# A change to a kernel

A Trainium2 kernel in raw Bass. Each change is traced through the code before it is run; then its result is given, and at the end why.

## The inputs

From the reference program:

~~~python
D_MODEL = 1024
BATCH = 1
SEQ = 128
DEPTH = 4
DEC_BATCH = 1
DEC_SEQ = 128
PAST_LEN = 128
GRID_W = 64
N_MIXERS = 3
N_POOL_LAYERS = (DEPTH + 2) // 3
N_ATTN_LAYERS = (DEPTH + 1) // 3
N_FOURIER_LAYERS = DEPTH // 3
POOL_WINDOWS = (2, 4, 8, 16)
POOL_GROUPS = 4
POOL_CH = D_MODEL // POOL_GROUPS
HEAD_DIM = 64
N_HEADS = D_MODEL // HEAD_DIM
WIN_ROWS = 8
WIN_COLS = 16
FOURIER_GROUPS = 4
N_EXPERTS = 16
N_EXPERT_GROUPS = 4
EXPERTS_PER_GROUP = N_EXPERTS // N_EXPERT_GROUPS
TOP_K = 2
D_EXPERT = 512
EPS = 1e-6
ATTN_SCALE = HEAD_DIM ** -0.5
kernel_name = 'hybrid_pool_natten_fourier_moe_dit_step'
_drawn_inputs = setup_inputs
def setup_inputs(seed: int = 0) -> dict:
    key = jax.random.key(seed)
    kk = jax.random.split(key, 24)
    D = D_MODEL
    def nrm(k, shape, s):
        return jax.random.normal(k, shape, jnp.float32) * s
    return {
        'x_prompt': nrm(kk[0], (BATCH, SEQ, D), 1.0),
        'x_sample': nrm(kk[1], (DEC_BATCH, DEC_SEQ, D), 1.0),
        'cache_k': nrm(kk[2], (DEC_BATCH, N_ATTN_LAYERS, PAST_LEN, N_HEADS, HEAD_DIM), 1.0),
        'cache_v': nrm(kk[3], (DEC_BATCH, N_ATTN_LAYERS, PAST_LEN, N_HEADS, HEAD_DIM), 1.0),
        'c': nrm(kk[4], (DEC_BATCH, D), 1.0),
        'c_ctx': nrm(kk[5], (D,), 1.0),
        'ada_w': nrm(kk[6], (DEPTH, D, 6 * D), 0.5 * D ** -0.5),
        'ada_b': nrm(kk[7], (DEPTH, 6 * D), 0.01),
        'norm1_g': 1.0 + nrm(kk[8], (DEPTH, D), 0.1),
        'norm2_g': 1.0 + nrm(kk[9], (DEPTH, D), 0.1),
        'pool_w': nrm(kk[10], (N_POOL_LAYERS, POOL_GROUPS, POOL_CH, POOL_CH), POOL_CH ** -0.5),
        'pool_scale': 1.0 + nrm(kk[11], (N_POOL_LAYERS, D), 0.1),
        'attn_wqkv': nrm(kk[12], (N_ATTN_LAYERS, D, 3 * D), D ** -0.5),
        'attn_wo': nrm(kk[13], (N_ATTN_LAYERS, D, D), D ** -0.5),
        'attn_rpb': nrm(kk[14], (N_ATTN_LAYERS, N_HEADS, 2 * WIN_ROWS - 1, 2 * WIN_COLS - 1), 0.1),
        'fourier_w': nrm(kk[15], (N_FOURIER_LAYERS, D, D), D ** -0.5),
        'router_w': nrm(kk[16], (D, N_EXPERTS), D ** -0.5),
        'router_b': nrm(kk[17], (N_EXPERTS,), 0.01),
        'moe_w_gate': nrm(kk[18], (DEPTH, N_EXPERTS, D, D_EXPERT), D ** -0.5),
        'moe_w_up': nrm(kk[19], (DEPTH, N_EXPERTS, D, D_EXPERT), D ** -0.5),
        'moe_w_down': nrm(kk[20], (DEPTH, N_EXPERTS, D_EXPERT, D), D_EXPERT ** -0.5),
        'final_norm_g': 1.0 + nrm(kk[21], (D,), 0.1),
    }
def setup_inputs(seed=0):
    import zlib
    import numpy as np
    out = dict(_drawn_inputs(seed))
    spreads = {}
    factors = {}
    for name, (base, spread) in spreads.items():
        noise = np.random.default_rng([zlib.crc32(name.encode()), seed]).standard_normal(out[name].shape)
        drawn = base * np.exp(spread * noise) if base else spread * noise
        out[name] = __import__('jax').numpy.asarray(drawn.astype(out[name].dtype))
    for name, factor in factors.items():
        out[name] = (out[name] * factor).astype(out[name].dtype)
    return out
~~~

## The kernel

This version passes the check below. Parts that the changes do not touch are left out, as marked.

~~~python
from contextlib import ExitStack
import numpy as np
import concourse.bass as bass
from concourse import mybir
F32 = mybir.dt.float32
F32R = mybir.dt.float32r
I32 = mybir.dt.int32
ALU = mybir.AluOpType
ACT = mybir.ActivationFunctionType
AX_X = mybir.AxisListType.X
P = 128
D = 1024
DB = D // P
SEQ = 128
NSEQ = 2
T = NSEQ * SEQ
DEPTH = 4
HEADS = 16
HD = 64
PAIRS = HEADS // 2
E = 16
GROUP = 4
NG = E // GROUP
# ... lines 24 to 26 left out
MAX_ROUNDS = T // SLOTS
# ... lines 28 to 33 left out
HALF = D // 2
RING = 12
UNIT = 2048
THIRDS = 3
# ... lines 38 to 51 left out
GROUP_UNITS = [
    (kind, e, h)
    for block, e in (("gu", 0), ("gu", 1), ("dn", 0), ("gu", 2), ("dn", 1), ("gu", 3), ("dn", 2), ("dn", 3))
    for kind, h in ([("gate", 0), ("up", 0), ("gate", 1), ("up", 1)] if block == "gu" else [("dn", 0), ("dn", 1)])
# ... lines 56 to 58 left out
LAYER_UNITS = NG * NU
UNIT_AT, EXPERTS_AT, FIRST_OF_LAYER = {}, [], []
_n = 0
for _l in range(DEPTH):
    FIRST_OF_LAYER.append(_n)
    for _u in BEFORE_EXPERTS[_l]:
        UNIT_AT[_u] = _n
        _n += 1
    EXPERTS_AT.append(_n)
# ... lines 68 to 73 stand in the diff
GATE_BANKS = [[(0, 1, 2), (0, 1, 1)], [(0, 1, 6), (0, 1, 7)], [(0, 1, 2), (0, 1, 2)], [(0, 1, 2), (0, 1, 2)]]
SQUARES = [2, 8, 3, 4, 3, 4, 3, 8, 3]
SQUARES_BY = [sum(SQUARES[:n + 1]) for n in range(2 * DEPTH + 1)]
PIECES = [1, 4, 2, 2, 2, 2, 2, 4, 2]
# ... lines 78 to 81 left out
VALS = NSEQ * NG + NSEQ
def host_constants():
    i = np.arange(P)
    base = np.zeros((P, C_END), np.float32)
# ... lines 86 to 96 left out
    j = np.arange(GROUP)
    base[:, C_BEFORE:C_BEFORE + 16] = (j[None, :] < j[:, None]).reshape(1, 16)
    base[:, C_THRESH:C_THRESH + 4 * VALS] = np.concatenate([np.tile(j - 1, NSEQ * NG), np.tile(j - 2, NSEQ)])[None, :]
    base[:, C_PARTS:C_PARTS + E] = i[:, None] % 32 == np.arange(E)[None, :]
    pool = np.zeros((P, 4, P), np.float32)
    for g, win in enumerate((2, 4, 8, 16)):
        lo = np.clip(i - win // 2, 0, SEQ)
        hi = np.clip(i - win // 2 + win, 0, SEQ)
# ... lines 105 to 113 left out
    wn = 2 * np.pi * np.outer(i, i) / SEQ
    four[:, 0:P] = np.cos(wn) / np.sqrt(SEQ)
    four[:, P:2 * P] = -np.sin(wn) / np.sqrt(SEQ)
# ... lines 117 to 125 left out
def build(nc, x_prompt, x_sample, cache_k, cache_v, c, c_ctx, ada_w, ada_b, norm1_g, norm2_g, pool_w,
# ... lines 127 to 130 left out
    with ctx:
        def sb(name, shape, dt=F32, stack=ctx):
            return stack.enter_context(nc.sbuf_tensor(name, shape, dt))
        def sem(name):
            return ctx.enter_context(nc.semaphore(name))
# ... lines 136 to 157 left out
        posx = sb("posx", [P, MAX_ROUNDS * NG + 1, NSEQ, GROUP])
        gx = sb("gx", [P, NG, NSEQ, GROUP])
        rounds = sb("rounds", [P, DEPTH], I32)
        r_sc = sb("r_sc", [P, NSEQ, E])
        r_val = sb("r_val", [P, VALS, GROUP])
        r_pair = sb("r_pair", [P, NSEQ * NG, 6])
        r_ge = sb("r_ge", [P, VALS, 16])
        r_by = sb("r_by", [P, 2, VALS, GROUP])
        r_top = sb("r_top", [P, VALS, GROUP])
        r_mask = sb("r_mask", [P, NSEQ, E])
        r_w = sb("r_w", [P, NSEQ, E])
        r_den = sb("r_den", [P, NSEQ])
# ... lines 170 to 175 stand in the diff
        iota = const[:, C_IOTA:C_IOTA + SLOTS]
        limits = const[:, C_LIMITS:C_LIMITS + 3]
        before = const[:, C_BEFORE:C_BEFORE + 16]
        thresh = const[:, C_THRESH:C_THRESH + 4 * VALS].rearrange("p (n e) -> p n e", e=GROUP)
        parts = const[:, C_PARTS:C_PARTS + E]
        cond = vecs[:, 0:16]
        with ExitStack() as moe:
            hT = sb("hT", [P, DB, T], F32, moe)
            xh = sb("xh", [P, NSEQ, D], F32, moe)
            h_hi = sb("h_hi", [P, NSEQ, D], F32R, moe)
# ... lines 186 to 192 stand in the diff
        with ExitStack() as moe2:
            sb("moe2_hT", [P, DB, T], F32, moe2)
            y_hi = sb("y_hi", [P, NSEQ, HALF], F32R, moe2)
            y_lo = sb("y_lo", [P, NSEQ, HALF], F32R, moe2)
        with ExitStack() as at:
            sb("at_hT", [P, DB, T], F32, at)
            soft = sb("soft", [P, 2, 2, 3 * P], F32, at)
            pT = sb("pT", [P, 2, 2, 3 * P], F32, at)
            qT = sb("qT", [P, DB, T], F32, at)
            kT = sb("kT", [P, DB, T], F32, at)
            vtok = sb("vtok", [P, NSEQ, D], F32, at)
            ckT = sb("ckT", [P, DB, SEQ], F32, at)
# ... lines 205 to 209 left out
        with ExitStack() as at2:
            sb("at2_hT", [P, DB, T], F32, at2)
            braw = sb("braw", [P, HEADS, P], F32, at2)
        with ExitStack() as pl:
            sb("pl_hT", [P, DB, T], F32, pl)
# ... lines 215 to 220 left out
        with ExitStack() as fr:
            sb("fr_hT", [P, DB, T], F32, fr)
            sb("fr_xh", [P, NSEQ, D], F32, fr)
            fsum = sb("fsum", [P, 2, DB, T], F32, fr)
            fT = sb("fT", [P, DB, T], F32, fr)
            sb("fr_experts", [P, 4 * D], F32, fr)
            kfour = sb("kfour", [P, 2 * P + 1024], F32, fr)
        part_sums = xh[:, 0, 0:T]
        oT, knew = hT, ck
        gain = hT[:, 0:4, :].rearrange("p b t -> p (b t)")
        ps = ctx.enter_context(nc.psum_tensor("ps", [P, 8, 512], F32))
# ... lines 232 to 264 left out
        s_link = sem("s_link")
# ... lines 266 to 296 left out
        s_thi = sem("s_thi")
        s_tlo = sem("s_tlo")
        s_mask = sem("s_mask")
        s_pos = sem("s_pos")
# ... lines 301 to 310 stand in the diff
        s_xg = sem("s_xg")
        s_oht = sem("s_oht")
        s_ohs = sem("s_ohs")
        s_guc = sem("s_guc")
# ... lines 315 to 324 left out
        EMPTIED_BY = [(JOBS[:i + 1].count("a"), JOBS[:i + 1].count("d")) for i in range(len(JOBS))]
# ... lines 326 to 334 left out
        def _(sp):
# ... lines 336 to 353 left out
            def group(l, base, k):
                it = sp.snap(base + k)
                e0 = sp.snap((k & (NG - 1)) * GROUP)
                for v, (kind, e, h) in enumerate(GROUP_UNITS):
                    u = EXPERTS_AT[l] + v
                    sp.wait_ge(s_used, used(u - RING, l, it))
                    sp.sem_inc(s_issue, 1)
                    w = {"gate": moe_w_gate, "up": moe_w_up, "dn": moe_w_down}[kind]
                    flat = w[l, e0 + e, :, :].rearrange("(p b) n -> p (b n)", p=P)
                    load(u, flat[:, h * UNIT:(h + 1) * UNIT])
            base = 0
            for l in range(DEPTH):
                before_experts(l, base)
                with sp.Fori(0, NG) as k:
                    group(l, base, k)
                sp.wait_ge(s_rounds, l + 1)
                n = sp.value_load(rounds[0:1, l:l + 1], min_val=1, max_val=MAX_ROUNDS)
                with sp.If(n > 1):
                    with sp.Fori(NG, n * NG) as k:
                        group(l, base, k)
                base = sp.snap(base + n * NG)
            for s in range(NSEQ):
                for r in range(2):
                    sp.wait_ge(s_yo, 2 * s + r + 1)
                    cols = slice(r * HALF, (r + 1) * HALF)
                    sp.dma_start((y_prompt, y_sample)[s][0][:, cols], x[:, s, cols]).then_inc(s_out, 16)
# ... lines 380 to 441 left out
        def _(ac):
# ... lines 443 to 456 left out
            def normed_rows(n, src):
# ... lines 458 to 462 left out
                for r in range(2):
                    nc.scalar.activation(xh[:, 0, r * HALF:(r + 1) * HALF], src[r], ACT.Copy, scale=rs[:, 0:1]).then_inc(s_xha, 1)
# ... lines 465 to 472 left out
            def new_rows():
                for r in range(2):
                    nc.scalar.activation(X_ROWS[r], SUMS[r], ACT.Copy).then_inc(s_xa, 1)
            def modulated(l, which, n):
                ac.wait_ge(s_mod, 3 * l + (1 if which == 0 else 3))
                for j in (0, 2):
                    ac.wait_ge(s_hp, 4 * TURNED_BEFORE[n] + j + 1)
                    for b in (2 * j, 2 * j + 1):
                        for s in range(NSEQ):
                            at = (b % 2) * T + s * SEQ
                            ins = nc.scalar.activation(hT[:, b, s * SEQ:(s + 1) * SEQ], ps[:, HT_BANKS[n % 2][j], at:at + SEQ],
                                                       ACT.Identity, scale=amul[:, l, which, b, s:s + 1],
                                                       bias=mods[:, l, 3 * which * DB + b, s:s + 1])
                    ins.then_inc(s_ha, 1)
            def first_gate_rows(l, s):
                for j in range(2):
                    ac.wait_ge(s_bc1, 4 * l + 2 * s + j + 1)
                    nc.scalar.activation(gb[:, s, j * HALF:(j + 1) * HALF], ps[:, GATE_BANKS[l][s][j], :],
                                         ACT.Copy).then_inc(s_gb, 1)
            def second_gate_row(l, s):
                ac.wait_ge(s_bc2, 2 * l + s + 1)
                nc.scalar.activation(g2x[:, s, :], ps[:, GATE_BANKS[l][s][2], :], ACT.Copy).then_inc(s_g2x, 1)
# ... lines 495 to 499 left out
            def mixer_pool(l):
                j = l // 3
                for g in (0, 2):
                    ac.wait_ge(s_z, 3 * j + g + 1)
                    nc.scalar.activation(ztok[:, g, :, :].rearrange("p s n -> p (s n)"), ps[:, B_ACC + g, :],
                                         ACT.Copy).then_inc(s_za, 1)
# ... lines 506 to 515 left out
            def attention(l, base):
                def empty(i, dst, src):
                    nc.scalar.activation(dst, src, ACT.Copy).then_inc(s_ja, 1)
                def part(i):
                    return ps[:, job_bank(i), :].rearrange("p (d t) -> p d t", d=2)
                for i in (0, 2):
                    ac.wait_ge(s_job, JOB_DONE[i])
                    empty(i, qT[:, 2 * i:2 * i + 2, :], part(i))
                for i in (4, 6):
                    ac.wait_ge(s_job, JOB_DONE[i])
                    empty(i, kT[:, 2 * (i - 4):2 * (i - 4) + 2, :], part(i))
# ... lines 527 to 543 left out
                def copy_turned(hp):
# ... lines 545 to 547 left out
                    nc.scalar.activation(pT[:, hp % 2, :, :], ps[:, 0:2, 0:3 * P], ACT.Copy).then_inc(s_pts, 1)
# ... lines 549 to 559 left out
            def token_sums(l):
                ac.wait_ge(s_mod, 3 * l + 1)
                for b in range(0, DB, 2):
                    ac.wait_ge(s_f1, b + 1)
                    for s in range(NSEQ):
                        ins = nc.scalar.activation(fsum[:, :, b, s * SEQ:(s + 1) * SEQ],
                                                   ps[:, b % 3, s * T:(s + 1) * T].rearrange("p (i n) -> p i n", i=2),
                                                   ACT.Copy, scale=amul[:, l, 0, b, s:s + 1])
                    ins.then_inc(s_f1a, 1)
            def fourier(l):
                for g in range(4):
                    ac.wait_ge(s_f2, g + 1)
                    nc.scalar.activation(fT[:, 2 * g:2 * g + 2, :], ps[:, SPECTRUM_BANKS[g], :].rearrange("p (d t) -> p d t", d=2),
                                         ACT.Copy).then_inc(s_f2a, 1)
                gate_rows(l)
                projected(l)
            def router(l):
# ... lines 577 to 579 left out
                def high(i):
                    ac.wait_ge(s_tok, 4 * l + i + 1)
                    m = (i % 2) * 64
                    nc.scalar.activation(h_hi[:, i // 2, :].rearrange("p (b m) -> p b m", b=DB)[:, :, m:m + 64],
                                         ps[:, TOKEN_BANKS[i], :].rearrange("p (m b) -> p b m", b=DB), ACT.Copy).then_inc(s_thi, 1)
# ... lines 585 to 587 left out
                                     ACT.Sigmoid).then_inc(s_sig, 1)
                for i in range(1, 4):
                    high(i)
                nc.scalar.preload_act_table(ACT.Silu)
# ... lines 592 to 597 stand in the diff
                                         ps[:, (B_G, B_T)[j % 2], :], ACT.Copy).then_inc(s_xg, 1)
                def copy_gate_up(e):
                    ac.wait_ge(s_used, used(EXPERTS_AT[l] + AT_IN_GROUP[("up", e, 1)], l, it))
                    nc.scalar.activation(gu[:, :, :], ps[:, B_GU, :].rearrange("p (m j) -> p j m", j=FB),
                                         ACT.Copy).then_inc(s_guc, 1)
                def silu(e):
                    ac.wait_ge(s_turn, it4 + (e + 1))
                    nc.scalar.activation(sg[:, :, :], ps[:, B_T, :].rearrange("p (j c) -> p j c", c=P)[:, :, 0:SLOTS],
                                         ACT.Silu).then_inc(s_silu, 1)
                def high_y(e):
                    if e > 0 or not first:
                        ac.wait_ge(s_cmb, it4 + e)
                    for s in range(NSEQ):
# ... lines 611 to 620 stand in the diff
                    high_y(e - 1)
                    silu(e)
                copy_gate_up(GROUP - 1)
                silu(GROUP - 1)
                high_y(GROUP - 2)
                high_y(GROUP - 1)
            base = 0
            for l in range(DEPTH):
# ... lines 629 to 654 left out
                group(l, ac.snap(base + 0), True)
                ac.wait_ge(s_rounds, l + 1)
                n = ac.value_load(rounds[0:1, l:l + 1], min_val=1, max_val=MAX_ROUNDS)
                with ac.Fori(1, n * NG) as k:
                    group(l, ac.snap(base + k), False)
                base = ac.snap(base + n * NG)
# ... lines 661 to 664 left out
        def _(v):
            links = [0]
            def link(ins):
                links[0] += 1
                ins.then_inc(s_link, 1)
                v.wait_ge(s_link, links[0])
# ... lines 671 to 676 stand in the diff
                v.wait_ge(s_sq, SQUARES_BY[n])
                if PIECES[n] == 1:
                    link(v.tensor_copy(ss[:, :], ssq[:, :, 0]))
                else:
                    link(v.tensor_reduce(ss[:, :], ssq[:, :, 0:PIECES[n]], AX_X, ALU.add))
                v.tensor_scalar(ms[:, :], ss[:, :], 1.0 / D, EPS, ALU.mult, ALU.add).then_inc(s_ms, 1)
                v.wait_ge(s_rt, n + 1)
                link(v.reciprocal(rs[:, :], rt[:, :]))
                link(v.scalar_tensor_tensor(newton[:, :], rs[:, :], -0.5, rs[:, :], ALU.mult, ALU.mult))
                link(v.tensor_tensor(newton[:, :], newton[:, :], ms[:, :], ALU.mult))
                v.scalar_tensor_tensor(rs[:, :], newton[:, :], 1.5, rs[:, :], ALU.add, ALU.mult).then_inc(s_rs, 1)
                v.wait_ge(s_rs, n + 1)
            X_ROWS = [x[:, 1, r * HALF:(r + 1) * HALF] for r in range(2)]
            SUMS = [ps[:, B_ACC + 2 + r, :] for r in range(2)]
# ... lines 691 to 693 left out
            def new_rows(l, base):
# ... lines 695 to 698 left out
                link(v.scalar_tensor_tensor(xh[:, 1, HALF:D], X_ROWS[1], 1.0, X_ROWS[1], ALU.mult, ALU.mult,
                                            accum_out=ssq[:, 1, 1:2]))
            def modulated(l, which, n):
                v.wait_ge(s_mod, 3 * l + (1 if which == 0 else 3))
                for j in (1, 3):
                    v.wait_ge(s_hp, 4 * TURNED_BEFORE[n] + j + 1)
                    for b in (2 * j, 2 * j + 1):
                        for s in range(NSEQ):
                            at = (b % 2) * T + s * SEQ
                            ins = v.tensor_scalar(hT[:, b, s * SEQ:(s + 1) * SEQ], ps[:, HT_BANKS[n % 2][j], at:at + SEQ],
                                                  amul[:, l, which, b, s:s + 1], mods[:, l, 3 * which * DB + b, s:s + 1],
                                                  ALU.mult, ALU.add)
                    ins.then_inc(s_hd, 1)
            def ada_rows(t, l, base):
                v.wait_ge(s_used, used(UNIT_AT[("ada", t, ADA_UNITS - 1)], l, base))
                v.wait_ge(s_adab[t % 2], 64 * (t // 2 + 1))
                v.tensor_tensor(rows[:, :], ps[:, B_ADA, :], adabr[:, t % 2, :], ALU.add).then_inc(s_rows, 1)
                of, cc = t // THIRDS, t % THIRDS
# ... lines 717 to 719 left out
                if cc == 1 and KINDS[of] == 0:
                    v.wait_ge(s_psr, 32 * (of // 3 + 1))
                    v.tensor_tensor(grow[half, of % 2, :], rows[half, :], psr[half, :], ALU.mult).then_inc(s_grow, 1)
                elif cc > 0:
                    v.tensor_copy(grow[half, of % 2, :], rows[half, :]).then_inc(s_grow, 1)
            def ada_mods(t):
                of, cc = t // THIRDS, t % THIRDS
                v.wait_ge(s_adat, t + 1)
                ins = v.tensor_copy(mods[:, of, cc * 16:(cc + 1) * 16, :].rearrange("p (j m) s -> p j m s", j=4),
                                    ps[:, B_ADA, :].rearrange("p (m j r) -> p j m r", m=4, j=4)[:, :, :, 0:NSEQ])
                if cc == 1:
                    ins.then_inc(s_mod, 1)
                else:
                    link(ins)
                    which = cc // 2
                    gain = vecs[:, 16 + which * 32 + of * DB:16 + which * 32 + (of + 1) * DB]
                    v.scalar_tensor_tensor(amul[:, of, which, :, :], mods[:, of, (1 + 3 * which) * DB:(2 + 3 * which) * DB, :], 1.0,
                                           gain.unsqueeze(2).to_broadcast([P, DB, NSEQ]), ALU.add, ALU.mult).then_inc(s_mod, 1)
            def add_piece(bank_piece, gate, piece):
                link(v.tensor_tensor(gate, bank_piece, gate, ALU.mult))
                v.tensor_tensor(piece, piece, gate, ALU.add).then_inc(s_xr, 1)
            def mixer_pool(l):
                j = l // 3
                v.wait_ge(s_z, 3 * j + 2)
                v.tensor_copy(ztok[:, 1, :, :].rearrange("p s n -> p (s n)"), ps[:, B_ACC + 1, :]).then_inc(s_zd, 1)
                v.wait_ge(s_used, used(UNIT_AT[("pool", j, 0)], l, bases[l]))
                v.tensor_copy(ztok[:, 3, :, :].rearrange("p s n -> p (s n)"), ps[:, B_ACC + 3, :]).then_inc(s_zd, 1)
            def pool_added(l):
                j = l // 3
                v.wait_ge(s_gb, 4 * (l + 1))
                for g in range(4):
                    v.wait_ge(s_pm, 4 * j + g + 1)
                    cols = slice(g * 256, (g + 1) * 256)
                    add_piece(ps[:, B_ACC + g, :].rearrange("p (s n) -> p s n", s=NSEQ), gb[:, :, cols],
                              x[:, :, cols])
            def projected(l, name, done_before, banks):
                for cc in range(2):
                    cols = slice(cc * HALF, (cc + 1) * HALF)
# ... lines 758 to 763 left out
            def attention(l):
# ... lines 765 to 768 left out
                def part(i):
# ... lines 770 to 778 left out
                for b in range(4):
                    v.wait_ge(s_job, JOB_DONE[FLIPS + b])
                    v.tensor_tensor(bias[:, 4 * b:4 * b + 4, :], ps[:, job_bank(FLIPS + b), :].rearrange("p (h k) -> p h k", h=4),
                                    mask, ALU.add).then_inc(s_jd, 1)
# ... lines 783 to 797 left out
                def normalise(hp):
# ... lines 799 to 801 left out
                    for half, (a, b) in enumerate(((0, P), (P, 3 * P))):
                        r = mstat[:, par, 0, half:4:2].unsqueeze(2).to_broadcast([P, 2, b - a])
                        ins = v.tensor_tensor(soft[:, par, :, a:b], soft[:, par, :, a:b], r, ALU.mult)
                    ins.then_inc(s_prob, 1)
                def copy_output(hp):
                    v.wait_ge(s_o, hp + 1)
                    v.tensor_copy(oT[:, hp, :], ps[:, 2, 0:T]).then_inc(s_os, 1)
# ... lines 809 to 824 left out
            def token_sums(l):
                v.wait_ge(s_mod, 3 * l + 1)
                for b in range(1, DB, 2):
                    v.wait_ge(s_f1, b + 1)
                    for s in range(NSEQ):
                        ins = v.tensor_scalar(fsum[:, :, b, s * SEQ:(s + 1) * SEQ],
                                              ps[:, b % 3, s * T:(s + 1) * T].rearrange("p (i n) -> p i n", i=2),
                                              amul[:, l, 0, b, s:s + 1], None, ALU.mult)
                    ins.then_inc(s_f1d, 1)
                    if b % 4 == 3:
# ... lines 835 to 837 left out
                        v.scalar_tensor_tensor(first, mods[:, l, b - 3:b + 1, :], SEQ ** 0.5, first, ALU.mult, ALU.add).then_inc(s_f1s, 1)
# ... lines 839 to 842 left out
            def low(l, i):
# ... lines 844 to 847 left out
                v.tensor_tensor(lo, ps[:, TOKEN_BANKS[i], :].rearrange("p (m b) -> p b m", b=DB), hi.bitcast(F32),
                                ALU.subtract).then_inc(s_tlo, 1)
            def router(l):
                v.wait_ge(s_part, l + 1)
                v.tensor_copy(part_sums, ps[:, B_PART, 0:T]).then_inc(s_sums, 1)
# ... lines 853 to 855 left out
                sel = r_val[:, 0:NSEQ * NG, :]
                link(v.tensor_tensor(sel.rearrange("p (s g) e -> p s (g e)", s=NSEQ), sc,
                                     rb[:, :].unsqueeze(1).to_broadcast([P, NSEQ, E]), ALU.add))
                at = 0
                for i in range(3):
                    m = 3 - i
                    ins = v.tensor_tensor(r_pair[:, :, at:at + m], sel[:, :, i:i + 1].to_broadcast([P, NSEQ * NG, m]),
                                          sel[:, :, i + 1:4], ALU.add)
                    at += m
                link(ins)
                link(v.tensor_reduce(r_val[:, NSEQ * NG:VALS, :].rearrange("p s g -> p (s g)"), r_pair[:, :, :], AX_X, ALU.max))
                val = r_val[:, :, :]
                ge = r_ge[:, :, :].rearrange("p n (i j) -> p n i j", i=4)
                link(v.tensor_tensor(ge, val.unsqueeze(2).to_broadcast([P, VALS, 4, 4]),
                                     val.unsqueeze(3).to_broadcast([P, VALS, 4, 4]), ALU.is_ge))
                link(v.tensor_tensor(r_ge[:, :, :], r_ge[:, :, :], before.unsqueeze(1).to_broadcast([P, VALS, 16]), ALU.mult))
                v.tensor_reduce(r_by[:, 0, :, :], ge, AX_X, ALU.add)
                link(v.tensor_reduce(r_by[:, 1, :, :], r_ge[:, :, :].rearrange("p n (i j) -> p n j i", i=4), AX_X, ALU.add))
                link(v.tensor_tensor(r_top[:, :, :], r_by[:, 0, :, :], r_by[:, 1, :, :], ALU.subtract))
                link(v.tensor_tensor(r_top[:, :, :], r_top[:, :, :], thresh, ALU.is_lt))
                mask = r_mask[:, :, :]
                best = r_top[:, NSEQ * NG:VALS, :].rearrange("p s g -> p (s g)")
                v.tensor_tensor(mask.rearrange("p s (g e) -> p (s g) e", e=GROUP), r_top[:, 0:NSEQ * NG, :],
                                best.unsqueeze(2).to_broadcast([P, NSEQ * NG, GROUP]), ALU.mult).then_inc(s_mask, 1)
# ... lines 880 to 884 left out
                link(v.scalar_tensor_tensor(pm.rearrange("p s g e -> p s (g e)"),
                                            ps[:, B_LOG, 2 * E:4 * E].rearrange("p (s e) -> p s e", s=NSEQ),
                                            1.0, mask, ALU.add, ALU.mult))
                def places(r):
                    return v.tensor_scalar(posx[:, r * NG:(r + 1) * NG, :, :], pm.rearrange("p s g e -> p g s e"),
                                           -1.0 - SLOTS * r, None, ALU.add)
                link(places(0))
            def after_first_places(l):
                mask, sc, pm = r_mask[:, :, :], r_sc[:, :, :], r_pm[:, :, :, :]
                link(v.tensor_tensor(r_w[:, :, :], sc, mask, ALU.mult))
                link(v.tensor_reduce(r_den[:, :], r_w[:, :, :], AX_X, ALU.add))
                link(v.reciprocal(r_den[:, :], r_den[:, :]))
# ... lines 897 to 903 stand in the diff
                    v.tensor_scalar(posx[:, r * NG:(r + 1) * NG, :, :], pm.rearrange("p s g e -> p g s e"),
                                    -1.0 - SLOTS * r, None, ALU.add)
                link(v.tensor_reduce(r_cnt[:, 0:1], ps[:, B_LOG, 4 * E:5 * E], AX_X, ALU.max))
                link(v.tensor_tensor(r_cnt[:, 1:4], r_cnt[:, 0:1].to_broadcast([P, 3]), limits, ALU.is_gt))
                link(v.tensor_reduce(r_cnt[:, 4:5], r_cnt[:, 1:4], AX_X, ALU.add))
                v.tensor_scalar(rounds[:, l:l + 1], r_cnt[:, 4:5], 1.0, None, ALU.add).then_inc(s_rounds, 1)
                v.wait_ge(s_rounds, l + 1)
            bases = [0]
            for l in range(DEPTH):
# ... lines 913 to 955 left out
                def onehots(group, count):
                    pos = posx[:, :, :, :].rearrange("p k s e -> p (k s e)")[:, bass.ds(group * 8, 8)]
                    v.tensor_tensor(onehot[:, :, :, 0:SLOTS].rearrange("p s e c -> p (s e) c"),
                                    iota.unsqueeze(1).to_broadcast([P, 8, SLOTS]),
                                    pos.unsqueeze(2).to_broadcast([P, 8, SLOTS]), ALU.is_equal).then_inc(s_oh, 1)
                    v.wait_ge(s_oh, count)
                def onehots_again(group):
                    pos = posx[:, :, :, :].rearrange("p k s e -> p (k s e)")[:, bass.ds(group * 8, 8)]
# ... lines 964 to 972 stand in the diff
                                        ps[:, B_T, :].rearrange("p (j c) -> p j c", c=P)[:, :, SLOTS:2 * SLOTS],
                                        ALU.mult).then_inc(s_prod, 1)
                    def output(e):
                        v.wait_ge(s_used, used(EXPERTS_AT[l] + AT_IN_GROUP[("dn", e, 1)], l, it))
                        v.wait_ge(s_y, it8 + (2 * GROUP + 2 * e))
                        for s in range(NSEQ):
                            v.scalar_tensor_tensor(y[:, s, :], ps[:, B_Y, :], gslot[:, e:e + 1], g2x[:, s, :],
                                                   ALU.mult, ALU.mult).then_inc(s_yf, 1)
                    def low_y(e):
                        if e > 0 or not first:
                            v.wait_ge(s_cmb, it4 + e)
# ... lines 984 to 994 stand in the diff
                        if e == GROUP - 2:
                            product(GROUP - 1)
                        low_y(e)
                        if e < GROUP - 2:
                            product(e + 1)
                v.wait_ge(s_posx, 1)
# ... lines 1001 to 1006 stand in the diff
                    ada_mods(3)
                v.wait_ge(s_g2x, 2 * (l + 1))
                group(v.snap(base + 0), 1, True)
                n = v.value_load(rounds[0:1, l:l + 1], min_val=1, max_val=MAX_ROUNDS)
                with v.Fori(1, n * NG) as k:
                    group(v.snap(base + k), v.snap(k + 1), False)
                bases.append(v.snap(base + n * NG))
# ... lines 1014 to 1016 left out
            for s in range(NSEQ):
                for r in range(2):
                    cols = slice(r * HALF, (r + 1) * HALF)
                    src = ps[:, B_ACC + r, :] if s == 0 else x[:, s, cols]
                    v.scalar_tensor_tensor(x[:, s, cols], src, rs[:, s:s + 1], gain[:, cols],
                                           ALU.mult, ALU.mult).then_inc(s_yo, 1)
        @block.tensor
        def _(pe):
# ... lines 1025 to 1036 left out
            def fill(l, part, base):
                t, ends = FILLS[l]
                ada(t, ends[part], ends[part + 1], l, base)
            def ada_turn(t):
                pe.wait_ge(s_rows, t + 1)
                for m in range(4):
                    mm = pe.transpose(ps[:, B_ADA, m * P:(m + 1) * P], rows[:, m * P:(m + 1) * P], ident)
                mm.then_inc(s_adat, 1)
            def normed(n):
                for j in range(4):
# ... lines 1047 to 1051 left out
                    for b in (2 * j, 2 * j + 1):
                        for s in range(NSEQ):
                            at = (b % 2) * T + s * SEQ
                            mm = pe.transpose(ps[:, HT_BANKS[n % 2][j], at:at + SEQ], xh[:, s, b * P:(b + 1) * P], ident)
# ... lines 1056 to 1121 left out
            def attention(l, base):
# ... lines 1123 to 1164 left out
                flat = braw[:, :, :].rearrange("p h k -> p (h k)")
# ... lines 1166 to 1185 left out
                def scores(hp):
                    if hp >= 2:
                        pe.wait_ge(s_max, hp - 1)
                    for i, (q, keys) in enumerate(((qT[:, hp, 0:SEQ], kT[:, hp, 0:SEQ]), (qT[:, hp, SEQ:T], kT[:, hp, SEQ:T]),
                                                   (qT[:, hp, SEQ:T], ckT[:, hp, :]))):
                        for e in range(2):
                            part = slice(e * HD, (e + 1) * HD)
# ... lines 1193 to 1202 left out
                def attend(hp):
# ... lines 1204 to 1206 left out
                    for i, (at, values) in enumerate(((0, vtok[:, 0, :]), (SEQ, vtok[:, 1, :]), (SEQ, cv[:, :]))):
                        for e in range(2):
                            cols = slice((2 * hp + e) * HD, (2 * hp + e + 1) * HD)
# ... lines 1210 to 1266 left out
            def router(l, base):
# ... lines 1268 to 1274 left out
                def by_token(i):
                    s, half = i // 2, i % 2
                    for n in range(4):
                        mm = pe.transpose(ps[:, TOKEN_BANKS[i], n * P:(n + 1) * P], hT[:, 4 * half + n, s * SEQ:(s + 1) * SEQ], ident)
# ... lines 1279 to 1283 left out
                for s in range(NSEQ):
                    mm = pe.matmul(ps[:, B_LOG, s * E:(s + 1) * E], part_sums[:, s * SEQ:(s + 1) * SEQ], parts, start=True, stop=True)
# ... lines 1286 to 1288 left out
                def begin(i):
                    pe.matmul(ps[:, B_ACC + i, :], ident, x[:, i // 2, (i % 2) * HALF:(i % 2 + 1) * HALF],
# ... lines 1291 to 1311 left out
            pe.transpose(ps[:, 0, 0:80], vrow[0:80, :], ident[0:80, 0:80]).then_inc(s_vt, 1)
            pe.wait_ge(s_cact, 1)
            base = 0
            for l in range(DEPTH):
# ... lines 1316 to 1348 left out
                    fourier(l, base)
                    normed(2 * l + 1)
                    ada_turn(10)
                router(l, base)
# ... lines 1353 to 1358 stand in the diff
                        if j >= 2:
                            pe.wait_ge(s_xg, it4 + (j - 1))
                        for d in range(2):
                            b = 2 * j + d
                            n2 = 0
                            for h in (h_hi, h_lo):
                                for s in range(NSEQ):
                                    mm = pe.matmul(ps[:, (B_G, B_T)[j % 2], d * 256:(d + 1) * 256], h[:, s, b * P:(b + 1) * P],
                                                   onehot[:, s, :, 0:SLOTS], start=(n2 == 0), stop=(n2 == 3))
                                    n2 += 1
                        mm.then_inc(s_ga, 1)
                    def gate_up(e, h):
                        ug, uu = at + AT_IN_GROUP[("gate", e, h)], at + AT_IN_GROUP[("up", e, h)]
                        if e > 0 and h == 0:
                            pe.wait_ge(s_guc, it4 + e)
                        wg, wu = unit(ug, l, it), unit(uu, l, it)
# ... lines 1375 to 1380 left out
                            mu = pe.matmul(ps[SLOTS:P, B_GU, :], xg[:, b, e, :], wu[:, i * F:(i + 1) * F],
                                           start=(b == 0), stop=(b == DB - 1))
                        mg.then_inc(s_used, 1)
                        mu.then_inc(s_used, 1)
# ... lines 1385 to 1409 stand in the diff
                            mm = pe.transpose(ps[:, B_T, j * P:(j + 1) * P], gu[:, j, :], ident)
                        mm.then_inc(s_turn, 1)
# ... lines 1412 to 1418 stand in the diff
                            w = unit(at + AT_IN_GROUP[("dn", e, h)], l, it)
                            for i in range(2):
                                j = 2 * h + i
                                for r in range(2):
                                    mm = pe.matmul(ps[r * SLOTS:(r + 1) * SLOTS, B_Y, :], act[:, j, :],
                                                   w[:, i * D + r * HALF:i * D + (r + 1) * HALF],
                                                   start=(j == 0), stop=(j == FB - 1))
                            mm.then_inc(s_used, 1)
                    def combine(e, it8, ago=0):
                        for s in range(NSEQ):
                            pe.wait_ge(s_y, it8 + (2 * GROUP * (1 - ago) + 2 * e + s + 1))
# ... lines 1430 to 1436 stand in the diff
                    gather(0)
                    gather(1)
                    if not first:
                        combine(GROUP - 1, it8, 1)
# ... lines 1441 to 1463 left out
                combine = group(pe.snap(base + 0), 0, True)
                pe.wait_ge(s_rounds, l + 1)
                n = pe.value_load(rounds[0:1, l:l + 1], min_val=1, max_val=MAX_ROUNDS)
                with pe.Fori(1, n * NG) as k:
                    combine = group(pe.snap(base + k), pe.snap(k & (NG - 1)), False)
                base = pe.snap(base + n * NG)
                if l + 1 < DEPTH:
                    fill(l + 1, 0, base)
                combine(GROUP - 1, pe.snap(base * 8), 1)
# ... lines 1473 to 1497 left out
~~~

## The check

Each version is built for the chip and then run in the instruction-level simulator with its race detector on. The run must end, and the outputs must be finite and agree with the reference within bounds. A version can fail by a data race, a semaphore race, a deadlock, NaN or inf, wrong values, a read of memory that it has not written, or a refusal by the build. The simulator fills memory that was never written with NaN and refuses most reads of bytes that still belong to an earlier tile.

## Change 1, to the kernel above

~~~diff
--- before.py
+++ after.py
@@ -68,6 +68,9 @@
     _n += LAYER_UNITS
 B_GU, B_T, B_Y, B_G, B_ACC = 0, 1, 2, 3, 4
 B_ADA = B_G
+TURNED_BANKS = [B_T, B_Y, B_G]
+GATES_W = 2 * GROUP
+TURNED_W = SEQ + GATES_W
 HT_BANKS = [[0, 1, 2, 0], [B_ACC, B_ACC + 1, B_ACC + 2, B_ACC + 3]]
 B_PART, B_LOG, TOKEN_BANKS = 0, B_Y, [B_ACC, B_ACC + 1, B_ACC + 2, B_T]
 JOB_BANKS = [0, 4, 5, 6, 7]
@@ -170,6 +173,8 @@
         r_pm = sb("r_pm", [P, NSEQ, NG, GROUP])
         r_cnt = sb("r_cnt", [P, 8])
         gslot = sb("gslot", [P, GROUP])
+        gpair = sb("gpair", [P, GROUP, 2])
+        idg = sb("idg", [P, NSEQ, TURNED_W], F32R)
         ident = const[:, C_IDENT:C_IDENT + P]
         tri = const[:, C_TRI:C_TRI + P]
         ones = const[:, C_ONES:C_ONES + P]
@@ -186,7 +191,7 @@
             h_lo = sb("h_lo", [P, NSEQ, D], F32R, moe)
             xg = sb("xg", [P, DB, GROUP, SLOTS], F32, moe)
             onehot = sb("onehot", [P, NSEQ, GROUP, P], F32R, moe)
-            onehotT = sb("onehotT", [P, GROUP, T], F32R, moe)
+            onehotT = sb("onehotT", [P, GROUP * NSEQ, TURNED_W], F32R, moe)
             gu = sb("gu", [P, FB, P], F32, moe)
             sg = sb("sg", [P, FB, SLOTS], F32, moe)
             act = sb("act", [P, FB, SLOTS], F32, moe)
@@ -301,10 +306,9 @@
         s_posx = sem("s_posx")
         s_rounds = sem("s_rounds")
         s_oh = sem("s_oh")
-        s_gx = sem("s_gx")
+        s_idg = sem("s_idg")
         s_oh2 = sem("s_oh2")
-        s_gs = sem("s_gs")
-        s_gse = sem("s_gse")
+        s_gslot = sem("s_gslot")
         s_yf = sem("s_yf")
         s_yh = sem("s_yh")
         s_ga = sem("s_ga")
@@ -592,6 +596,7 @@
             def group(l, it, first):
                 it4 = ac.snap(it * 4)
                 it8 = ac.snap(it * 8)
+                it3 = ac.snap(it * 3)
                 for j in range(4):
                     ac.wait_ge(s_ga, it4 + (j + 1))
                     nc.scalar.activation(xg[:, 2 * j:2 * j + 2, :, :].rearrange("p b e s -> p (b e s)"),
@@ -611,10 +616,11 @@
                         ac.wait_ge(s_yf, it8 + (2 * e + s + 1))
                         nc.scalar.activation(y_hi[:, s, :], y[:, s, :], ACT.Copy).then_inc(s_yh, 1)
                 copy_gate_up(0)
-                for i in range(2):
-                    ac.wait_ge(s_oht, it * 2 + (i + 1))
-                    nc.scalar.activation(onehotT[:, 2 * i:2 * i + 2, :].rearrange("p e t -> p (e t)"),
-                                         ps[:, (B_G, B_T)[i], :], ACT.Copy).then_inc(s_ohs, 1)
+                for i in range(3):
+                    n = min(3, GROUP * NSEQ - 3 * i)
+                    ac.wait_ge(s_oht, it3 + (i + 1))
+                    nc.scalar.activation(onehotT[:, 3 * i:3 * i + n, :].rearrange("p e t -> p (e t)"),
+                                         ps[:, TURNED_BANKS[i], 0:n * TURNED_W], ACT.Copy).then_inc(s_ohs, 1)
                 silu(0)
                 for e in range(1, GROUP - 1):
                     copy_gate_up(e)
@@ -671,6 +677,8 @@
             v.wait_ge(s_vt, 1)
             v.tensor_copy(vecs[:, :], ps[:, 0, 0:80]).then_inc(s_vecs, 1)
             v.memset(posx[:, MAX_ROUNDS * NG, :, :], -1.0).then_inc(s_posx, 1)
+            for s in range(NSEQ):
+                v.tensor_copy(idg[:, s, 0:SEQ], ident).then_inc(s_idg, 1)
             v.memset(grow[:, :, :], 0.0).then_inc(s_y, 2 * GROUP)
             v.wait_ge(s_vecs, 1)
             def norm_chain(n):
@@ -897,7 +905,7 @@
                 for s in range(NSEQ):
                     ins = v.tensor_scalar(gx[:, :, s, :], r_w[:, s, :].rearrange("p (g e) -> p g e", g=NG),
                                           r_den[:, s:s + 1], None, ALU.mult)
-                ins.then_inc(s_gx, 1)
+                link(ins)
             def rounds_of(l):
                 pm = r_pm[:, :, :, :]
                 for r in range(1, MAX_ROUNDS):
@@ -964,9 +972,16 @@
                     v.tensor_tensor(onehot[:, :, :, SLOTS:P].rearrange("p s e c -> p (s e) c"),
                                     iota.unsqueeze(1).to_broadcast([P, 8, SLOTS]),
                                     pos.unsqueeze(2).to_broadcast([P, 8, SLOTS]), ALU.is_equal).then_inc(s_oh2, 1)
+                def gate_columns(group, count):
+                    gate = gx[:, :, :, :].rearrange("p g s e -> p (g s e)")[:, bass.ds(group * 8, 8)].rearrange("p (s e) -> p s e", s=NSEQ)
+                    cols = idg[:, :, SEQ:TURNED_W].rearrange("p s (e i) -> p s e i", i=2)
+                    v.tensor_copy(cols[:, :, :, 0], gate).then_inc(s_idg, 1)
+                    v.wait_ge(s_idg, count * 2 + (NSEQ - 1))
+                    v.tensor_tensor(cols[:, :, :, 1], gate, cols[:, :, :, 0].bitcast(F32), ALU.subtract).then_inc(s_idg, 1)
                 def group(it, k_next, first):
                     it4 = v.snap(it * 4)
                     it8 = v.snap(it * 8)
+                    it3 = v.snap(it * 3)
                     def product(e):
                         v.wait_ge(s_silu, it4 + (e + 1))
                         v.tensor_tensor(act[:, :, :], sg[:, :, :],
@@ -984,11 +999,18 @@
                         for s in range(NSEQ):
                             v.wait_ge(s_yh, it8 + (2 * e + s + 1))
                             v.tensor_tensor(y_lo[:, s, :], y[:, s, :], y_hi[:, s, :].bitcast(F32), ALU.subtract).then_inc(s_y, 1)
-                    v.wait_ge(s_gs, it + 1)
-                    v.tensor_copy(gslot[:, :], ps[:, B_Y, 0:GROUP]).then_inc(s_gse, 1)
-                    v.wait_ge(s_oht, it * 2 + 2)
+                    v.wait_ge(s_ohs, it3 + 3)
+                    flat = onehotT[:, :, :].rearrange("p e t -> p (e t)").bitcast(F32)
+                    per = NSEQ * TURNED_W + 2
+                    of = [bass.AP(tensor=flat.tensor, offset=flat.offset + s * TURNED_W + SEQ, ap=[flat.ap[0], [per, GROUP], [1, 2]])
+                          for s in range(NSEQ)]
+                    v.tensor_tensor(gpair[:, :, :], of[0], of[1], ALU.add).then_inc(s_gslot, 1)
+                    v.wait_ge(s_gslot, it * 2 + 1)
+                    v.tensor_tensor(gslot[:, :], gpair[:, :, 0], gpair[:, :, 1], ALU.add).then_inc(s_gslot, 1)
                     onehots(k_next, it + (l + 2))
                     onehots_again(k_next)
+                    gate_columns(v.snap(k_next & (NG - 1)), it + (l + 2))
+                    v.wait_ge(s_gslot, it * 2 + 2)
                     product(0)
                     for e in range(GROUP):
                         output(e)
@@ -1001,6 +1023,7 @@
                 onehots(0, base + (l + 1))
                 onehots_again(0)
                 after_first_places(l)
+                gate_columns(0, base + (l + 1))
                 rounds_of(l)
                 if l == 0:
                     ada_rows(3, 0, 0)
@@ -1353,6 +1376,7 @@
                 def group(it, g, first):
                     it4 = pe.snap(it * 4)
                     it8 = pe.snap(it * 8)
+                    it3 = pe.snap(it * 3)
                     oh = pe.snap(it + (l + 1))
                     at = EXPERTS_AT[l]
                     def gather(j):
@@ -1385,25 +1409,20 @@
                     def turn_onehots():
                         pe.wait_ge(s_oh2, oh)
                         pe.wait_ge(s_xg, it4 + 4)
-                        pe.wait_ge(s_gx, l + 1)
-                        gate = gx[:, :, :, :].rearrange("p g s e -> p (g s e)")[:, bass.ds(g * 8, 8)]
-                        for e in range(GROUP):
-                            for s in range(NSEQ):
-                                at2 = (e % 2) * T + s * SEQ
-                                mm = pe.transpose(ps[:, (B_G, B_T)[e // 2], at2:at2 + SEQ], onehot[:, s, e, :].bitcast(F32), ident)
-                            if e % 2:
-                                mm.then_inc(s_oht, 1)
+                        pe.wait_ge(s_idg, oh * 2 + NSEQ)
                         if first:
                             pe.wait_ge(s_rounds, l + 1)
-                        for e in range(GROUP):
-                            for s in range(NSEQ):
-                                mm = pe.matmul(ps[:, B_Y, e:e + 1], onehot[:, s, e, :].bitcast(F32), gate[:, s * 4 + e:s * 4 + e + 1],
-                                               start=(s == 0), stop=(s == 1))
-                        mm.then_inc(s_gs, 1)
+                        for i in range(GROUP * NSEQ):
+                            e, s = i // NSEQ, i % NSEQ
+                            at2 = (i % 3) * TURNED_W
+                            mm = pe.matmul(ps[:, TURNED_BANKS[i // 3], at2:at2 + TURNED_W], onehot[:, s, e, :], idg[:, s, :],
+                                           start=True, stop=True)
+                            if i % 3 == 2 or i == GROUP * NSEQ - 1:
+                                mm.then_inc(s_oht, 1)
                     def turn(e):
                         pe.wait_ge(s_guc, it4 + (e + 1))
                         if e == 0:
-                            pe.wait_ge(s_ohs, it * 2 + 2)
+                            pe.wait_ge(s_ohs, it3 + 1)
                         else:
                             pe.wait_ge(s_prod, it4 + e)
                         for j in range(FB):
@@ -1412,7 +1431,7 @@
                     def down(e):
                         pe.wait_ge(s_prod, it4 + (e + 1))
                         if e == 0:
-                            pe.wait_ge(s_gse, it + 1)
+                            pe.wait_ge(s_ohs, it3 + 2)
                         else:
                             pe.wait_ge(s_yf, it8 + 2 * e)
                         for h in range(2):
@@ -1430,7 +1449,7 @@
                             for of in (y_hi, y_lo):
                                 for r in range(2):
                                     part = slice(r * SLOTS, (r + 1) * SLOTS)
-                                    mm = pe.matmul(ps[:, B_ACC + 2 * s + r, :], onehotT[part, e, s * SEQ:(s + 1) * SEQ],
+                                    mm = pe.matmul(ps[:, B_ACC + 2 * s + r, :], onehotT[part, NSEQ * e + s, 0:SEQ],
                                                    of[part, s, :], start=False, stop=False, skip_group_check=True)
                         mm.then_inc(s_cmb, 1)
                     pe.wait_ge(s_oh, oh)
~~~

### Trace

1. Hunks in order.
 - Constants: `TURNED_BANKS = [1, 2, 3]`, `GATES_W = 8`, `TURNED_W = 136`.
 - Tensors: new `gpair` (32 bytes per partition) and `idg` F32R (1088 bytes). `onehotT` goes from [P,4,256] to [P,8,136], +256 bytes.
 - Semaphores: `s_gx`, `s_gs`, `s_gse` give way to `s_idg`, `s_gslot`.
 - ScalarE: three copies of the turned banks, `it3` counts.
 - VectorE: identity into `idg`; the `gx` increment becomes a link; `gate_columns`; `gslot` now comes from SBUF `onehotT`.
 - TensorE: eight transposes and eight N=1 matmuls become eight N=136 matmuls; waits of `turn(0)` and `down(0)` change; `combine` is reindexed.

2. `idg` identity part. `v.tensor_copy(idg[:, s, 0:SEQ], ident)` reads the constants. It follows `v.wait_ge(s_vt, 1)`, and the increment of `s_vt` is on a TensorE transpose that itself uses `ident`. The constants have landed. The two copies leave `s_idg` = 2.

3. `s_idg` counts.
 - Layer 0 start: count 1. The hi copy makes 3, the wait is 1*2+1 = 3, the subtract makes 4. TensorE has `oh` = 1 and waits 1*2+2 = 4.
 - Group it=0 calls with count 2: 5, wait 5, then 6. At it=1 `oh` = 2, wait 6.
 - With n=1, layer 0 makes five calls and ends at 12. Layer 1 has base 4, count 6: 13, wait 13, then 14; TensorE `oh` = 4+2 = 6, wait 14.
 - Every wait equals the total so far, and only VectorE increments. The subtract reads hi only after the wait for hi.

4. Are the gates ready when `gate_columns` reads `gx`? `link(ins)` waits for the second `gx` write, and the first precedes it on the strict FIFO VectorE queue. For it=0, `k_next` = 1 and the slice is 8:16. For the last k=3, `k_next & 3` = 0: initialised, finite columns nobody uses, since the next layer rewrites them. `v.snap` of a plain number has a printed parallel in `ac.snap(base + 0)` with base 0.

5. Can VectorE overwrite `idg` or `onehot` while TensorE still reads them? The rewrite follows `v.wait_ge(s_ohs, it3 + 3)`. The third ScalarE copy follows the third `s_oht`, incremented by matmul i=7. Matmuls complete in program order by the Trainium skill's TensorE page, so all eight have read. `bass.ds(0, 8)` at a later layer start comes after that wait too. Closed.

6. `s_oht` and `s_ohs` arithmetic. Increments fall at i=2, 5 and 7: three per group. ScalarE waits it3+1, +2, +3 and copies n = 3, 3, 2 blocks: 408, 408 and 272 columns, all written, all below 512. Slices 0:3, 3:6, 6:8 cover `onehotT`. Each block is a single `start=True, stop=True` matmul; a later start clears bits and not data, so neighbours in the bank survive.

7. Bank reuse going in. B_T and B_G held gather results; `pe.wait_ge(s_xg, it4 + 4)` covers all four copies. B_Y is also B_LOG, read by `rounds_of`; `pe.wait_ge(s_rounds, l + 1)` now stands ahead of every write in the first group. The increment of `s_rounds` does not depend on `turn_onehots`, so no cycle arises. In later groups `combine(GROUP - 1, it8, 1)` comes before. It waits for `s_y` from `low_y(3)`, which follows both `output(3)` reads of B_Y.

8. Bank reuse going out.
 - `turn(0)` rewrites B_T after it3+1, the B_T copy.
 - `down(0)` rewrites B_Y after it3+2, the B_Y copy.
 - B_G has no such wait. The next printed writer is `gather(0)` of the next group, behind `pe.wait_ge(s_oh, oh)`; that `onehots` follows VectorE's it3+3. `fill(l + 1, 0, base)` also writes B_G, after the last group. There TensorE has passed `down(3)`, which waits for `s_prod`, and VectorE's products follow it3+3. Closed for the printed lines. Lines 1441 to 1463 are left out and cannot be checked for a write of B_G.

9. `combine(0)` reads `onehotT` blocks 0 and 1, `combine(3)` blocks 6 and 7, while `turn(0)` waits only for the first copy. `combine` waits for `s_y`, and `low_y` runs after VectorE's wait for it3+3. All copies are finished. ScalarE's next overwrite follows turning matmuls issued after `combine(GROUP - 1, it8, 1)`, or after the final combine of the layer.

10. Values. The matmul gives out[c, t] = onehot[t, c], the wanted transpose, in both 64-row halves. Gate column 2e+i of block 2e+s sits at (2e+s)*136 + 128 + 2e + i = s*136 + 128 + e*274 + i. The code has `per` = 272+2 = 274 and offset `s * TURNED_W + SEQ`: equal, the last element being 136+128+822+1 = 1087 < 1088. A slot holds at most one token, so one product with 1.0 survives per sum. Hi is already F32R and lo is its remainder, so adding the sequences and then hi+lo restores the gate closely.

11. Legality. Both matmul operands are F32R, as in `gather`; they are written as F32R by VectorE (`is_equal`, copy, subtract). Moving width is 136, output is in one bank. The sum for `gpair` reads two SBUF operands starting at partition 0, with a hand-built pattern whose dim 0 is `flat.ap[0]` and which stays inside the row. The Trainium skill's SBUF rule on partitions holds.

12. `s_gslot`: the first add makes 2it+1, waited; the second makes 2it+2, waited before `product(0)` and hence before `output`. The wait sits after the onehot work, but nothing in between reads `gslot`. Its old readers precede on the same queue, and their completion reaches VectorE through `s_yf`, ScalarE's `high_y` and `s_yh`, awaited in `low_y` before the next group.

13. Does the longer VectorE wait make a cycle? ScalarE reaches the onehot copies after `copy_gate_up(0)`, which needs gathers and gate/up matmuls. VectorE's next onehots are needed only by the next group, and `turn(0)` needs `s_guc` and `s_ohs`. No printed edge returns to VectorE.

14. Aliased space. `moe` was 8+8+8+8+8+4+4+2+1+1 = 52 KiB; now `act` ends at 52 KiB + 256. `fr` keeps 8+8+16+8+16 = 56 KiB ahead of `kfour`, so an early load of it is clear. The five lines at the end of `at` and those in `pl` are left out; whether something loaded early begins at 52 KiB cannot be shown. The whole SBUF total cannot be formed; permanent growth is 1120 bytes.

15. Weighing. No fault is found in counts, banks, values or operands. The riskiest new access is the third bank B_G being reused without a direct TensorE wait. `v.wait_ge(s_ohs, it3 + 3)` ahead of `onehots(k_next, ...)` closes it. What remains is the unseen alias layout and the unseen middle of the TensorE group. The forecast is a pass.

Verdict before the run: it passes the check (chance of passing: 79 in 100).

### Result

The version passed the check. It also gave the right result on a Trainium2 chip.

## Why change 1 passed

A near version failed with a data race:

~~~text
RaceCondition: Single-core race (core 0)
READ(gpair) without proper synchronization with prior op WRITE(gpair) which is DVE instruction #148, but this READ is only synchronized with DVE instructions through #147.
Prior Instruction I-3541 : DVE TensorTensor wait:S[s_ohs]>=R[DVE_tmp_3538] out=[dt.float32@gpair_set:[[8, 128], [1, 8]]] in=[dt.float32@onehotT_set+128:[[1088, 128], [274, 4], [1, 2]], dt.float32@onehotT_set+264:[[1088, 128], [274, 4], [1, 2]]] op=AluOpType.add  update:S[s_link]++1
[cut]
~~~

From that version to this one:

~~~diff
--- before.py
+++ after.py
@@ -309,4 +309,5 @@
         s_idg = sem("s_idg")
         s_oh2 = sem("s_oh2")
+        s_gslot = sem("s_gslot")
         s_yf = sem("s_yf")
         s_yh = sem("s_yh")
@@ -972,8 +973,9 @@
                                     iota.unsqueeze(1).to_broadcast([P, 8, SLOTS]),
                                     pos.unsqueeze(2).to_broadcast([P, 8, SLOTS]), ALU.is_equal).then_inc(s_oh2, 1)
-                def gate_columns(group):
+                def gate_columns(group, count):
                     gate = gx[:, :, :, :].rearrange("p g s e -> p (g s e)")[:, bass.ds(group * 8, 8)].rearrange("p (s e) -> p s e", s=NSEQ)
                     cols = idg[:, :, SEQ:TURNED_W].rearrange("p s (e i) -> p s e i", i=2)
-                    link(v.tensor_copy(cols[:, :, :, 0], gate))
+                    v.tensor_copy(cols[:, :, :, 0], gate).then_inc(s_idg, 1)
+                    v.wait_ge(s_idg, count * 2 + (NSEQ - 1))
                     v.tensor_tensor(cols[:, :, :, 1], gate, cols[:, :, :, 0].bitcast(F32), ALU.subtract).then_inc(s_idg, 1)
                 def group(it, k_next, first):
@@ -1003,9 +1005,11 @@
                     of = [bass.AP(tensor=flat.tensor, offset=flat.offset + s * TURNED_W + SEQ, ap=[flat.ap[0], [per, GROUP], [1, 2]])
                           for s in range(NSEQ)]
-                    link(v.tensor_tensor(gpair[:, :, :], of[0], of[1], ALU.add))
-                    link(v.tensor_tensor(gslot[:, :], gpair[:, :, 0], gpair[:, :, 1], ALU.add))
+                    v.tensor_tensor(gpair[:, :, :], of[0], of[1], ALU.add).then_inc(s_gslot, 1)
+                    v.wait_ge(s_gslot, it * 2 + 1)
+                    v.tensor_tensor(gslot[:, :], gpair[:, :, 0], gpair[:, :, 1], ALU.add).then_inc(s_gslot, 1)
                     onehots(k_next, it + (l + 2))
                     onehots_again(k_next)
-                    gate_columns(v.snap(k_next & (NG - 1)))
+                    gate_columns(v.snap(k_next & (NG - 1)), it + (l + 2))
+                    v.wait_ge(s_gslot, it * 2 + 2)
                     product(0)
                     for e in range(GROUP):
@@ -1020,5 +1024,5 @@
                 onehots_again(0)
                 after_first_places(l)
-                gate_columns(0)
+                gate_columns(0, base + (l + 1))
                 rounds_of(l)
                 if l == 0:
@@ -1406,5 +1410,5 @@
                         pe.wait_ge(s_oh2, oh)
                         pe.wait_ge(s_xg, it4 + 4)
-                        pe.wait_ge(s_idg, oh + NSEQ)
+                        pe.wait_ge(s_idg, oh * 2 + NSEQ)
                         if first:
                             pe.wait_ge(s_rounds, l + 1)
~~~

The easiest place to break is the pair of dependent VectorE adds through `gpair`, inside `group`, which also runs under `v.Fori(1, n * NG)`. The Trainium skill's VectorE page gives the rule: the DRAIN does not make a same-engine read after write safe, and a semaphore does.

The near version used `link` there. The code shows that `links[0] += 1` runs once, when Python builds the loop body, while the increment of `s_link` runs on every trip. On a later trip the fixed `v.wait_ge(s_link, links[0])` is already met by earlier increments. The message fits: the write of `gpair` is I-3541 with `update:S[s_link]++1`, and its reader is synchronized only through #147, not #148. It does not print the trip, so a second or later trip is likely.

This version waits on run-time values: `v.wait_ge(s_gslot, it * 2 + 1)` between the adds and `it * 2 + 2` before `product(0)`. The same repair stands in `gate_columns`, where `s_idg` is awaited at `count * 2 + (NSEQ - 1)` between the hi copy and the subtract. TensorE's wait became `oh * 2 + NSEQ` because each call now adds two. The printed `group` body holds no `link`, so it no longer puts the Python count behind `s_link` for later layers.

The trace in hindsight. The forecast was right. Steps 3 and 12 decided it: `s_idg` runs 3, 4, then 5, 6, and `s_gslot` 2it+1, 2it+2, each wait equal to the total at that point. They never say why a run-time count is needed inside `Fori`, and step 15 ranked the reuse of B_G as riskiest instead.

Step 13 is false in "No printed edge returns to VectorE": `turn_onehots` waits for `s_oh2`, `s_idg` and, in the first group, `s_rounds`, all raised by VectorE. No cycle follows, because those increments precede VectorE's wait for `s_ohs`.

Steps 8 and 14 left doubts on left-out lines: another write of B_G and the alias layout. The passing run shows no fault from either in the simulator; the separate chip run gave the right result.

To carry over. When dependent VectorE instructions are added to a body that also runs under `Fori`, check that the wait between them uses a value computed from the run-time iteration, not a Python counter such as `links[0]` that advances only while the body is built.
